# A change to a kernel

A Trainium2 kernel in raw Bass. Each change is traced through the code before it is run; then its result is given, and at the end why.

## The inputs

From the reference program:

~~~python
D_MODEL = 1024
BATCH = 1
SEQ = 256
DEPTH = 2
MEM_LEN = 256
EPS = 1e-6
D_FF = 2816
CONV_WIDTH = 3
CONV_CH = D_MODEL // 2
SWA_HEADS = 8
SWA_KV_HEADS = 2
SWA_HEAD_DIM = 64
WINDOW = 128
MOBA_HEADS = 8
MOBA_KV_HEADS = 4
MOBA_HEAD_DIM = D_MODEL // MOBA_HEADS
MOBA_BLOCK = 256
MOBA_TOPK = 3
MOBA_Q_CHUNK = 16
REL_BUCKETS = 32
REL_MAX_DIST = 128
REL_HEADS = SWA_HEADS
XA_HEADS = 4
XA_HEAD_DIM = 128
XA_W = XA_HEADS * XA_HEAD_DIM
N_EVEN = (DEPTH + 1) // 2
N_ODD = DEPTH // 2
SWA_Q_W = SWA_HEADS * SWA_HEAD_DIM
SWA_KV_W = SWA_KV_HEADS * SWA_HEAD_DIM
EVEN_IN = 3 * CONV_CH + SWA_Q_W + 2 * SWA_KV_W
EVEN_MIX = CONV_CH + SWA_Q_W
MOBA_Q_W = MOBA_HEADS * MOBA_HEAD_DIM
MOBA_KV_W = MOBA_KV_HEADS * MOBA_HEAD_DIM
ODD_IN = MOBA_Q_W + 2 * MOBA_KV_W
DEPTH_2 = 1
CHUNK = 64
D_PLE = 256
D_CONV = 512
CONV_WIDTH_2 = 31
N_HEADS_GLA = 4
D_GLA_K = 256
D_GLA_V = 512
HEAD_K = D_GLA_K // N_HEADS_GLA
HEAD_V = D_GLA_V // N_HEADS_GLA
GATE_RANK = 16
GATE_TAU = 16.0
def setup_inputs(seed=0):
    out = dict(first_inputs(seed))
    for name, value in second_inputs(seed + 1).items():
        if name != "x":
            out[name + "_2"] = value
    return out
def setup_inputs(seed=0):
    import zlib
    import numpy as np
    out = dict(_drawn_inputs(seed))
    spreads = {}
    factors = {'ffn1_norm': 3.516,
     'ev_sinks': 4.247,
     'xa_norm': 8.0,
     'mem_norm': 8.0,
     'ffn2_norm': 5.214,
     'conv_b_2': 3.878,
     'conv_ln_g_2': 3.096,
     'conv_ln_b_2': 8.0,
     'gate_b_2': 3.905,
     'gla_norm_2': 3.432,
     'ffn2_norm_2': 3.567,
     'ple_norm_2': 7.155}
    for name, (base, spread) in spreads.items():
        noise = np.random.default_rng([zlib.crc32(name.encode()), seed]).standard_normal(out[name].shape)
        drawn = base * np.exp(spread * noise) if base else spread * noise
        out[name] = __import__('jax').numpy.asarray(drawn.astype(out[name].dtype))
    for name, factor in factors.items():
        out[name] = (out[name] * factor).astype(out[name].dtype)
    return out
~~~

## The kernel

This version passes the check below. Parts that the changes do not touch are left out, as marked.

~~~python
from contextlib import ExitStack
import numpy as np
import concourse.bass as bass
from concourse import mybir
P = 128
T = 256
NT = T // P
D = 1024
KD = D // P
FF = 2816
UC = 256
NJ = FF // UC
HALF = 1024
SWA_GROUPS = [(0, [0, 1, 2, 3], 128), (0, [4, 5, 6, 7], 128)] + [(1, [h, h + 1], 256) for h in (0, 2, 4, 6)]
MOBA_GROUPS = SWA_GROUPS
XA_GROUPS = [(t, [h, h + 1], 256) for t in range(2) for h in (0, 2)]
# ... lines 17 to 22 stand in the diff
EPS = 1e-6
MASKED = -1e38
# ... lines 25 to 34 left out
VECTORS, COL_OF, _at = [], {}, 0
# ... lines 36 to 41 left out
    COL_OF[_name] = _at
# ... lines 43 to 54 left out
class Counter:
    def __init__(self, eng, sems):
        self.eng, self.sems, self.seen = eng, sems, {n: 0 for n in sems}
    def next(self, name, n=1):
        self.seen[name] += n
        self.eng.wait_ge(self.sems[name], self.seen[name])
    def skip(self, name, n):
        self.seen[name] += n
def build(nc, a, out):
    units = []
    def col_unit(w, c0):
        units.append((COLS, w.rearrange("(k p) f -> p k f", p=P)[:, :, c0:c0 + UC]))
    def row_unit(w, r0):
        units.append((ROWS, w[r0:r0 + UC, :].rearrange("(s p) n -> p s n", p=P)))
# ... lines 69 to 77 left out
    def ffn(gate, up, down):
        ffns.append((len(units), gate, up, down))
        ffn_units(gate, up, down)
# ... lines 81 to 83 left out
    def rows_of(w):
        for r in range(0, w.shape[0], UC):
            row_unit(w, r)
# ... lines 87 to 111 left out
    for c in (1024, 1280, 0, 512, 256, 768, 1536, 1792, 2048, 2304):
        col_unit(w, c)
    for r in (512, 768, 0, 256):
# ... lines 115 to 122 stand in the diff
        in_slot[u % RAW] += 32 if kind == PAIRED else 16
        landed.append(in_slot[u % RAW])
    with ExitStack() as ctx:
# ... lines 126 to 131 left out
        xT_hi = sb("xT_hi", [P, KD, T], F32R)
        xT_lo = sb("xT_lo", [P, KD, T], F32R)
# ... lines 134 to 143 left out
        ident = sb("ident", [P, P])
# ... lines 145 to 152 left out
        bank = ctx.enter_context(nc.psum_tensor("bank", [P, 8, 512], F32))
# ... lines 154 to 190 left out
        g_q, g_k = arena[:, 3200:3712], arena[:, 3712:4224]
# ... lines 192 to 208 left out
        p_out = arena[:, 7168:9216].rearrange("p (t d) -> p t d", t=NT)
        ple_gate = arena[:, 9216:11264].rearrange("p (t d) -> p t d", t=NT)
        def tap_diag(tile, j):
            hi, lo = (memT_hi, memT_lo) if tile == 2 else (yT_hi, yT_lo)
# ... lines 213 to 227 left out
        sem = {n: ctx.enter_context(nc.semaphore(n)) for n in names}
        raw_ready = [ctx.enter_context(nc.semaphore(f"raw_ready{i}")) for i in range(RAW)]
        block = ctx.enter_context(nc.Block())
        def d_bank(t, n):
            return bank[:, 4 + 2 * t + n, :]
        def raw_half(v):
            kind = units[v // 2][0]
            slot = raw[:, (v // 2) % RAW, :]
            hi, lo = w_hi[:, v % SPL, :], w_lo[:, v % SPL, :]
# ... lines 237 to 245 left out
        FFN_HALVES = 2 * 3 * NJ
# ... lines 247 to 249 left out
        def _(sp):
            def load(u, src, i=None):
# ... lines 252 to 258 left out
                elif kind == PAIRED:
                    for h in range(2):
                        dst = raw[:, slot, h * HALF:(h + 1) * HALF].rearrange("p (k c) -> p k c", k=KD)
                        sp.dma_start(dst, src[:, :, h, :]).then_inc(raw_ready[slot], 16)
                    return
                elif kind == ROWS:
                    dst = raw[:, slot, :].rearrange("p (s n) -> p s n", s=2)
                else:
                    dst = raw[:, slot, :].rearrange("p (k f) -> p k f", k=KD)
# ... lines 268 to 270 left out
            while u < len(units):
                if done < len(ffns) and u == ffns[done][0]:
                    _, gate, up, down = ffns[done]
# ... lines 274 to 298 left out
        def _(pool):
# ... lines 300 to 311 left out
            for b in range(32):
                lo, hi = 256 - starts[b + 1], 256 - starts[b]
# ... lines 314 to 329 left out
            for n, m in enumerate((conv_c[:, 0, :], conv_u, conv_c[:, 1, :], conv_u, conv_b[:, 0, :], conv_b[:, 1, :])):
                pool.wait_ge(sem["nat_sb"], 2 + n)
                m = m.rearrange("p (s t) -> p s t", s=2)
                pool.tensor_tensor(m, m, scale_row[:, None, :].to_broadcast([P, 2, T]), ALU.mult)\
                    .then_inc(sem["scaled"], 1)
            pool.wait_ge(sem["max_ready"], 6)
            pool.dma_start(bias[:, :, :].rearrange("p h c -> p (h c)"), bias_dram).then_inc(sem["bias_loaded"], 16)
            pool.wait_ge(sem["half_done"], 2 * ffns[3][0])
# ... lines 338 to 352 left out
            for tile in range(DVE_TILES, 4):
                hi, lo = (memT_hi, memT_lo) if tile == 2 else (yT_hi, yT_lo)
# ... lines 355 to 361 left out
            for n in range(2):
                pool.wait_ge(sem["nat_sb"], NAT_BEFORE_2 + 1 + 2 * n)
                m = glu[:, 2 * n:2 * n + 2, PAD:PAD + T]
                pool.tensor_tensor(m, m, scale_row[:, None, :].to_broadcast([P, 2, T]), ALU.mult)\
                    .then_inc(sem["scaled"], 1)
        N_GLA_CONST = 5 + 2 + 3
        @block.scalar
        def _(act):
            c = Counter(act, sem)
            v_next = [0]
            def split(i=None, v=None):
                v = v_next[0] if v is None else v
                if v >= n_half:
                    return
                slot = (v // 2) % RAW
                if v % 2 == 0:
                    need = landed[v // 2]
                    act.wait_ge(raw_ready[slot], need if i is None else need + 16 * LOOP_HALVES // 2 // RAW * i)
                if v >= SPL:
                    need = v - SPL + 1
                    act.wait_ge(sem["half_done"], need if i is None else need + LOOP_HALVES * i)
                src, hi, _ = raw_half(v)
                act.activation(hi, src, ACT.Copy).then_inc(sem["hi_ready"], 1)
                if i is None:
                    v_next[0] += 1
            def splits(n):
                for _ in range(n):
                    split()
            def mean_square(t, src=x, dst=mean_sq):
                if c.seen["mean_sq"]:
                    act.wait_ge(sem["mean_sq"], c.seen["mean_sq"])
                c.skip("mean_sq", 1)
                act.activation(junk, src[:, t, :], ACT.Square, scale=1.0 / 32,
# ... lines 395 to 402 stand in the diff
                        src = bank[:, 4 + k // 2, (k % 2) * T:(k % 2 + 1) * T]
                    else:
                        c.next("xT_psum")
                        src = bank[:, k, 0:T]
                    last = act.activation(hi[:, k, :], src, ACT.Copy, scale=gain_of(gain, k))
# ... lines 408 to 427 stand in the diff
                act.wait_ge(sem["gate_scaled"], plus(f.j0 + j + 1, 2))
# ... lines 429 to 432 left out
                act.activation(hid_hi[:, 2 * jb:2 * jb + 2, :], hidden[:, jb, :].rearrange("p (s t) -> p s t", s=2),
                               ACT.Copy).then_inc(sem["hidden_hi_ready"], 1)
# ... lines 435 to 446 left out
            def ffn():
                f = Ffn()
                f.v0, f.j0 = 2 * ffns[n_ffn[0]][0], NJ * n_ffn[0]
                assert v_next[0] == f.v0 + LEAD
                n_ffn[0] += 1
                ffn_step(f, 0)
                if n_ffn[0] == 1:
                    memory_norm()
                if n_ffn[0] == 6:
                    y_hi(1, lambda n: (yT_hi[:, 0:2, :], halves(bank[:, 5, :])))
                ffn_step(f, 1)
                with act.Fori(0, LOOPS) as i:
# ... lines 459 to 465 stand in the diff
                act.activation(dst, src, func).then_inc(sem["nat_sb"], 1)
            def evac_nat(n, dst, b, func=ACT.Copy):
                act.wait_ge(sem["half_done"], n)
# ... lines 469 to 471 left out
            def halves(m):
                return m.rearrange("p (s t) -> p s t", s=2)
            def softmax_exp(groups, sinks, scale=1.0, from_psum=False):
                for g, (t, heads, nk) in enumerate(groups):
                    c.next("max_ready")
                    for n in range(len(heads)):
                        m = 4 * g + n
                        dst = prob[:, g, n * nk:(n + 1) * nk]
# ... lines 480 to 493 left out
            def y_hi(n_banks, dst):
                for n in range(n_banks):
                    c.next("out_psum")
                    d, s = dst(n)
                    act.activation(d, s, ACT.Copy).then_inc(sem["y_hi_ready"], 1)
# ... lines 499 to 516 left out
            act.wait_ge(sem["half_done"], v + 6)
            for t in range(NT):
                last = act.activation(swa_v[:, t, :], bank[:, 3, t * P:(t + 1) * P], ACT.Copy,
                                      scale=rstd[:, t:t + 1])
# ... lines 521 to 543 left out
            splits(2)
# ... lines 545 to 551 stand in the diff
                splits(4)
                soft = softmax_exp(XA_GROUPS, False, 128.0 ** -0.5, from_psum=True)
                if kv:
                    mem_kv(4, lambda n: [next(soft) for _ in range(4 if n == 1 else 0)], (0, 1, 2))
                else:
                    for _ in soft:
# ... lines 558 to 564 stand in the diff
                    b = b0 + n % 2 if b0 == 6 else b0 + n
                    if n < 2:
                        evac(v + 2 + 2 * n, mem_k[:, 2 * n:2 * n + 2, :], b, src=halves(bank[:, b, :]))
# ... lines 568 to 585 left out
            for _ in soft:
                pass
# ... lines 588 to 594 stand in the diff
            norm("both")
            for t in range(NT):
                c.next("residual", 2)
# ... lines 598 to 613 left out
            act.activation(e_neg, g_cum, ACT.Exp, scale=-1.0 / 16).then_inc(sem["act_step"], 1)
# ... lines 615 to 617 left out
            act.activation(decay, decay_in, ACT.Exp, scale=1.0 / 16).then_inc(sem["act_step"], 1)
            c.next("act_step")
            for n in range(2):
                evac(v + 8 + 4 * n, glu[:, 2 * n:2 * n + 2, PAD:PAD + T], 1 + 2 * n, src=halves(bank[:, 1 + 2 * n, :]))
                splits(2)
                act.wait_ge(sem["proj_sb"], PROJ_BEFORE_2 + 4 + n)
                m = sig_b[:, 2 * n:2 * n + 2, :]
                act.activation(m, m, ACT.Sigmoid).then_inc(sem["nat_sb"], 1)
# ... lines 626 to 633 left out
            act.activation(k_nat, bank[:, 4, :], ACT.Copy).then_inc(sem["k_nat_ready"], 1)
# ... lines 635 to 648 left out
            for pair in (slice(0, 2), slice(2, 4)):
                c.next("ln_ready")
                for n in range(pair.start, pair.stop):
                    g, b = COL_OF["ln_g_2"] + n, COL_OF["ln_b_2"] + n
                    last = act.activation(conv_acc[:, n, :], centred[:, n, :], ACT.Silu, scale=cols[:, g:g + 1],
                                          bias=cols[:, b:b + 1])
# ... lines 655 to 678 stand in the diff
                mean_square(t)
        @block.vector
        def _(dve):
            c = Counter(dve, sem)
            v_next = [0]
# ... lines 684 to 686 left out
            def split(i=None, v=None):
                v = v_next[0] if v is None else v
                if v >= n_half:
                    return
                dve.wait_ge(sem["hi_ready"], v + 1 if i is None else v + 1 + LOOP_HALVES * i)
                src, hi, lo = raw_half(v)
                dve.tensor_tensor(lo, src, hi.bitcast(F32), ALU.subtract).then_inc(sem["lo_ready"], 1)
                if i is None:
                    v_next[0] += 1
            def splits(n):
                for _ in range(n):
                    split()
# ... lines 699 to 710 left out
            def rstd_of_both():
                c.next("mean_sq", 2)
# ... lines 713 to 720 stand in the diff
                        src = bank[:, 4 + k // 2, (k % 2) * T:(k % 2 + 1) * T]
                    else:
                        c.next("xT_hi_ready")
                        src = bank[:, k, 0:T]
                    last = dve.scalar_tensor_tensor(lo[:, k, :], src, gain_of(gain, k),
# ... lines 726 to 733 stand in the diff
                for t in range(NT):
                    last = dve.tensor_scalar(diag[:, t, :], ident[:, :], rstd[:, t:t + 1], None, ALU.mult)
                last.then_inc(sem["diag_ready"], 1)
            def final_norm():
                dve.wait_ge(sem["gain_loaded"], 16)
                for t in range(NT):
                    for n in range(2):
                        part = slice(n * 512, (n + 1) * 512)
                        dve.scalar_tensor_tensor(x[:, t, part], x[:, t, part], rstd[:, t:t + 1], gain_row[:, part],
                                                 ALU.mult, ALU.mult).then_inc(sem["residual"], 1)
# ... lines 744 to 749 left out
            def scaled(n, dst, b):
# ... lines 751 to 771 stand in the diff
                    scale_copy(4)
                both = scale_row[:, None, :].to_broadcast([P, 2, T])
                dve.wait_ge(sem["half_done"], plus(g_half + 2, LOOP_HALVES))
# ... lines 775 to 778 left out
                dve.wait_ge(sem["half_done"], plus(g_half + 4, LOOP_HALVES))
# ... lines 780 to 798 left out
            def ffn():
                f = Ffn()
                f.v0, f.j0 = 2 * ffns[n_ffn[0]][0], NJ * n_ffn[0]
                n_ffn[0] += 1
                ffn_step(f, 0)
                if n_ffn[0] == 1:
                    memory_norm()
                    for n in range(4):
                        c.next("bias_psum")
                        dve.tensor_copy(bias[:, 2 * n:2 * n + 2, :], halves(bank[:, 4 + n, :]))\
                            .then_inc(sem["bias_ready"], 1)
                if n_ffn[0] == 6:
                    y_lo(1, lambda n: (yT_lo[:, 0:2, :], halves(bank[:, 5, :]), yT_hi[:, 0:2, :]))
                ffn_step(f, 1)
                with dve.Fori(0, LOOPS) as i:
# ... lines 814 to 820 stand in the diff
                for g, (t, heads, nk) in enumerate(groups):
# ... lines 822 to 824 left out
                    if biased:
                        dst = prob[:, g, :].rearrange("p (h k) -> p h k", k=nk)
# ... lines 827 to 859 left out
            def y_lo(n_banks, dst):
                for n in range(n_banks):
                    c.next("y_hi_ready")
                    lo, src, hi = dst(n)
                    dve.tensor_tensor(lo, src, hi.bitcast(F32), ALU.subtract).then_inc(sem["y_lo_ready"], 1)
            def memory_norm():
# ... lines 866 to 873 left out
                link(dve.tensor_tensor(both_gains, cols[:, g:g + KD], bank[:, 7, T:T + KD], ALU.mult), "cols_ready")
                xT_los(COL_OF["mem"], memT_hi, memT_lo, by_bank=True)
# ... lines 876 to 885 stand in the diff
            dve.wait_ge(sem["sinks_loaded"], 16)
# ... lines 887 to 891 left out
            dve.wait_ge(sem["half_done"], v + 6)
            dve.tensor_tensor(swa_k, bank[:, 2, 0:T], scale_row[:, :], ALU.mult).then_inc(sem["proj_sb"], 1)
# ... lines 894 to 897 left out
            def conv(n):
                dve.wait_ge(sem["scaled"], 2 * n + 2)
# ... lines 900 to 930 left out
            for n in range(2):
                dve.wait_ge(sem["scaled"], 5 + n)
                dve.tensor_tensor(conv_y[:, n, :], conv_y[:, n, :], conv_b[:, n, :], ALU.mult)\
                    .then_inc(sem["conv_ready"], 1)
# ... lines 935 to 944 stand in the diff
                    scaled(v + 2 + 2 * n, q_sb[:, 2 * n:2 * n + 2, :], n)
                    splits(2)
                if kv:
                    splits(4)
                for _ in logits(XA_GROUPS, False, 128.0 ** -0.5, False):
                    pass
                for _ in normalise(XA_GROUPS, False):
                    pass
                if kv:
                    splits(2)
                probT_copies(XA_GROUPS, 1)
                y_lo(2, lambda n: (yT_lo[:, 0:4, n * P:(n + 1) * P], bank[:, n, :].rearrange("p (i q) -> p i q", i=4),
# ... lines 957 to 970 stand in the diff
                scaled(v + 2 + 2 * n, q_sb[:, 2 * n:2 * n + 2, :] if n < 4 else k_sb[:, 2 * n - 8:2 * n - 6, :], n)
# ... lines 972 to 991 left out
            y_lo(4, lambda n: (yT_lo[:, 4 * (n % 2):4 * (n % 2) + 4, (n // 2) * P:(n // 2 + 1) * P],
# ... lines 993 to 1012 stand in the diff
            for i in range(2):
                g = COL_OF["gate_b_2"] + i
# ... lines 1015 to 1029 left out
            dve.wait_ge(sem["proj_sb"], P1 + 3)
# ... lines 1031 to 1041 left out
            for n in range(2):
                dve.wait_ge(sem["nat_sb"], NAT_BEFORE_2 + 2 + 2 * n)
                dve.wait_ge(sem["scaled"], 6 + n + 1)
# ... lines 1045 to 1048 left out
            for n in range(DVE_TILES):
                b = COL_OF["conv_b_2"] + n
                dve.tensor_scalar(conv_acc[:, n, :], glu[:, n, 0:T], cols[:, w + n:w + n + 1], cols[:, b:b + 1],
                                  ALU.mult, ALU.add).then_inc(sem["conv_tap"], 1)
            def taps(lo, hi):
                with dve.Fori(lo, hi) as j:
                    for n in range(DVE_TILES):
                        dve.wait_ge(sem["conv_tap"], DVE_TILES * j + (n + 1 - DVE_TILES))
                        dve.scalar_tensor_tensor(conv_acc[:, n, :], glu[:, n, bass.ds(j, T)],
                                                 cols[:, bass.ds(4 * j + w + n, 1)], conv_acc[:, n, :],
                                                 ALU.mult, ALU.add).then_inc(sem["conv_tap"], 1)
# ... lines 1060 to 1063 left out
            for m, b in ((low_mask, 0), (up_mask, 2)):
                for h in range(2):
                    dst = score[:, h, :].rearrange("p (n t) -> p n t", n=4)
# ... lines 1067 to 1108 left out
            for pair in pairs:
                dve.tensor_tensor(centred[:, pair, :], centred[:, pair, :], ln_rstd[:, None, :].to_broadcast([P, 2, T]),
# ... lines 1111 to 1121 stand in the diff
                    part = slice(n * 512, (n + 1) * 512)
                    dve.wait_ge(sem["nat_sb"], NAT_BEFORE_2 + 8 + 2 + 2 * t + n + 1)
                    link(dve.tensor_tensor(ple_gate[:, t, part], ple_gate[:, t, part], p_out[:, t, part], ALU.mult))
                    dve.tensor_tensor(x[:, t, part], x[:, t, part], ple_gate[:, t, part], ALU.add)\
                        .then_inc(sem["residual"], 1)
# ... lines 1127 to 1132 left out
        def _(pe):
            c = Counter(pe, sem)
# ... lines 1135 to 1157 stand in the diff
                        last = products(dst[:, t, :], tuple(m[:, k, t * P:(t + 1) * P] for m in xs), w_cols(v, k),
                                        k == 0, k == KD - 1)
                last.then_inc(sem["half_done"], 1)
# ... lines 1161 to 1169 stand in the diff
                slot = v % SPL
                for t in range(NT):
# ... lines 1172 to 1175 left out
                last.then_inc(sem["half_done"], 2)
            def row_half(v, out_of, ys, tile, start, stop, i=None):
                split_ready(v, i)
                for t in range(NT):
                    for n in range(2):
# ... lines 1181 to 1226 stand in the diff
                    if j == NJ - 1:
                        last_rows(v, HID, 2 * (j % 2))
# ... lines 1229 to 1235 stand in the diff
                if n_ffn[0] == 1:
                    memory_and_vectors()
# ... lines 1238 to 1271 left out
            def memory_and_vectors():
# ... lines 1273 to 1278 left out
                pe.transpose(bank[:, 7, P:N_COLS], col_rows[0:n, 1, :], ident[0:n, 0:n]).then_inc(sem["vectors_psum"], 1)
# ... lines 1280 to 1282 left out
                for k in range(KD):
# ... lines 1284 to 1286 left out
                    if k % 2:
                        last.then_inc(sem["xT_psum"], 1)
# ... lines 1289 to 1303 left out
            pe.wait_ge(sem["first_gains_loaded"], 16)
# ... lines 1305 to 1315 stand in the diff
            natural(take(), bank[:, 3, 0:T].rearrange("p (t f) -> p t f", t=NT), X)
            col_unit(6, X)
# ... lines 1318 to 1334 left out
            for tile in (0, 1):
                row_half(take(), d_bank, Y, tile, False, False)
# ... lines 1337 to 1347 stand in the diff
                    c.next("nat_sb", 2)
                c.next("proj_sb", 2)
                score_groups(XA_GROUPS, lambda h, t: q_sb[:, h, t * P:(t + 1) * P], lambda h, nk: mem_k[:, h, :])
                if kv:
                    for b in (6, 7):
                        nat_unit(b, MEM)
                    c.next("nat_sb", 2)
                transpose_probs(XA_GROUPS)
                values(XA_GROUPS, lambda h, kb: mem_v[:, kb, h * P:(h + 1) * P],
                       lambda h, t: bank[:, t, h * P:(h + 1) * P], (3,))
# ... lines 1358 to 1372 stand in the diff
            c.next("nat_sb", 2)
# ... lines 1374 to 1381 left out
                   lambda h, t: bank[:, 4 + 2 * t + h // 4, (h % 4) * P:(h % 4 + 1) * P], (3, 7))
# ... lines 1383 to 1404 stand in the diff
                last = pe.matmul(bank[:, 7, i * T:(i + 1) * T], rank_w[:, i * P:(i + 1) * P], rank_x[:, :],
# ... lines 1406 to 1417 stand in the diff
            c.next("nat_sb", 4)
# ... lines 1419 to 1492 left out
            for tile in (0, 1):
                row_half(take(), d_bank, Y, tile, False, False)
# ... lines 1495 to 1508 stand in the diff
    from concourse.bass_utils import run_bass_kernel_spmd
# ... lines 1510 to 1519 left out
~~~

## The check

Each version is built for the chip and then run in the instruction-level simulator with its race detector on. The run must end, and the outputs must be finite and agree with the reference within bounds. A version can fail by a data race, a semaphore race, a deadlock, NaN or inf, wrong values, a read of memory that it has not written, or a refusal by the build. The simulator fills memory that was never written with NaN and refuses most reads of bytes that still belong to an earlier tile.

## Change 1, to the kernel above

~~~diff
--- before.py
+++ after.py
@@ -17,6 +17,7 @@
 PROJ_BEFORE_2 = 3 + 2 + 6 + 2
 NAT_BEFORE_2 = 7 + 4 + 2 + 4
 ACC_BEFORE_PLE = 3 * 11
+PLE_FIRST = 4
 RAW = 3
 SPL = 6
 LEAD = SPL - 1
@@ -115,8 +116,12 @@
         row_unit(a["w_out_2"][0], r)
     w = a["ffn2_w_in_2"][0]
     ffn(w[:, 0:FF], w[:, FF:2 * FF], a["ffn2_w_out_2"][0])
+    w = a["ple_w_gate_2"][0]
+    for r in (0, 256):
+        row_unit(w, r)
     rows_of(a["ple_w_proj_2"][0])
-    rows_of(a["ple_w_gate_2"][0])
+    for r in (512, 768):
+        row_unit(w, r)
     n_half = 2 * len(units)
     landed, in_slot = [], [0] * RAW
     for u, (kind, _) in enumerate(units):
@@ -395,8 +400,8 @@
                                accum_out=dst[:, t:t + 1]).then_inc(sem["mean_sq"], 1)
             def gain_of(gain, k):
                 return both_gains[:, k:k + 1] if gain == "both" else cols[:, gain + k:gain + k + 1]
-            def xT_his(gain, hi, by_bank=False):
-                for k in range(KD):
+            def xT_his(gain, hi, by_bank=False, ks=range(KD)):
+                for k in ks:
                     if by_bank:
                         if k % 2 == 0:
                             c.next("xT_psum")
@@ -408,20 +413,23 @@
                     if not by_bank or k % 2:
                         last.then_inc(sem["xT_hi_ready"], 1)
             def norm(gain, loaded=False):
-                if not loaded:
-                    c.next("residual", 2)
+                if loaded:
+                    xT_his(gain, xT_hi)
                     mean_square(0)
-                xT_his(gain, xT_hi)
-                if not loaded:
-                    c.next("residual", 2)
-                else:
-                    mean_square(0)
+                    mean_square(1)
+                    return
+                c.next("residual", 2)
+                mean_square(0)
+                xT_his(gain, xT_hi, ks=range(4))
+                c.next("residual", 2)
                 mean_square(1)
+                xT_his(gain, xT_hi, ks=range(4, KD))
+                split()
             def ffn_step(f, j, i=None):
                 g_half = f.v0 + (4 + 6 * (j - 1) if j else 0)
                 plus = (lambda k, n: k if i is None else k + n * i)
                 jb = j % 2
-                n_splits = 6 if 0 < j < NJ - 1 else (4 if j == 0 else 8)
+                n_splits = 6 if 0 < j < NJ - 1 else (4 if j == 0 else 7)
                 base = g_half + LEAD
                 for n in range(2):
                     split(i, base + n)
@@ -459,7 +467,7 @@
                     ffn_step(f, 2, i)
                     ffn_step(f, 3, i)
                 ffn_step(f, NJ - 1)
-                assert v_next[0] == f.v0 + FFN_HALVES + LEAD
+                assert v_next[0] == f.v0 + FFN_HALVES + LEAD - 1
             def evac(n, dst, b, func=ACT.Copy, src=None):
                 act.wait_ge(sem["half_done"], n)
                 src = bank[:, b, :] if src is None else src
@@ -545,7 +553,7 @@
             for n in range(2):
                 act.wait_ge(sem["conv_ready"], n + 1)
                 act.activation(yT_hi[:, 2 * n:2 * n + 2, :], halves(conv_y[:, n, :]), ACT.Copy).then_inc(sem["y_hi_ready"], 1)
-            splits(8)
+            splits(7)
             def cross(l, kv):
                 norm(COL_OF["xa"] + KD * l)
                 v = v_next[0] - LEAD
@@ -558,7 +566,7 @@
                         pass
                 probT_copies(XA_GROUPS, 0)
                 y_hi(2, lambda n: (yT_hi[:, 0:4, n * P:(n + 1) * P], bank[:, n, :].rearrange("p (i q) -> p i q", i=4)))
-                splits(6 if kv else 4)
+                splits(5 if kv else 3)
             def mem_kv(b0, between, split_after):
                 v = v_next[0] - LEAD
                 for n in range(4):
@@ -588,7 +596,7 @@
             probT_copies(MOBA_GROUPS, 0)
             y_hi(4, lambda n: (yT_hi[:, 4 * (n % 2):4 * (n % 2) + 4, (n // 2) * P:(n // 2 + 1) * P],
                                bank[:, 4 + n, :].rearrange("p (i q) -> p i q", i=4)))
-            splits(10)
+            splits(9)
             cross(1, False)
             norm(COL_OF["ffn2"] + KD)
             ffn()
@@ -655,24 +663,24 @@
                 last.then_inc(sem["act_step"], 1)
                 c.next("act_step")
                 act.activation(yT_hi[:, pair, :], conv_acc[:, pair, :], ACT.Copy).then_inc(sem["y_hi_ready"], 1)
-            splits(5)
+            splits(4)
             act.dma_start(p_in[:, :, :], a["p_2"][0, 0].rearrange("(t p) c -> p t c", p=P)).then_inc(sem["p_loaded"], 16)
             norm(COL_OF["ffn2_2"])
             ffn()
             norm(COL_OF["ple_2"])
             v = v_next[0] - LEAD
-            act.wait_ge(sem["half_done"], v + 2)
+            splits(10)
+            act.wait_ge(sem["half_done"], v + 2 + PLE_FIRST)
             for t in range(NT):
-                act.activation(p_out[:, t, :], bank[:, 2 * t:2 * t + 2, :].rearrange("p a c -> p (a c)"), ACT.Copy)\
+                act.activation(p_out[:, t, :], bank[:, 4 + 2 * t:6 + 2 * t, :].rearrange("p a c -> p (a c)"), ACT.Copy)\
                     .then_inc(sem["nat_sb"], 1)
-            splits(10)
             for t in range(NT):
                 for n in range(2):
                     if t == 1 and n == 1:
                         act.wait_ge(sem["half_done"], n_half)
                     else:
                         act.wait_ge(sem["acc_ready"], ACC_BEFORE_PLE + 2 * t + n + 1)
-                    act.activation(ple_gate[:, t, n * 512:(n + 1) * 512], d_bank(t, n), ACT.Sigmoid,
+                    act.activation(ple_gate[:, t, n * 512:(n + 1) * 512], bank[:, 2 * t + n, :], ACT.Sigmoid,
                                    scale=rstd[:, t:t + 1]).then_inc(sem["nat_sb"], 1)
             for t in range(NT):
                 c.next("residual", 2)
@@ -713,8 +721,8 @@
                 rsqrt(rstd, mean_sq, small[:, 4:6], small[:, 6:8])
             def gain_of(gain, k):
                 return both_gains[:, k:k + 1] if gain == "both" else cols[:, gain + k:gain + k + 1]
-            def xT_los(gain, hi, lo, by_bank=False):
-                for k in range(KD):
+            def xT_los(gain, hi, lo, by_bank=False, ks=range(KD)):
+                for k in ks:
                     if by_bank:
                         if k % 2 == 0:
                             c.next("xT_hi_ready")
@@ -726,8 +734,15 @@
                                                     hi[:, k, :].bitcast(F32), ALU.mult, ALU.subtract)
                     if not by_bank or k % 2:
                         last.then_inc(sem["xT_lo_ready"], 1)
-            def norm(gain):
-                xT_los(gain, xT_hi, xT_lo)
+            def norm(gain, loaded=False, scale=None, n_done=None):
+                if loaded:
+                    xT_los(gain, xT_hi, xT_lo)
+                else:
+                    xT_los(gain, xT_hi, xT_lo, ks=range(4))
+                    dve.wait_ge(sem["half_done"], n_done)
+                    residual_part(1, 1, scale)
+                    xT_los(gain, xT_hi, xT_lo, ks=range(4, KD))
+                    split()
                 rstd_of_both()
                 if gain == "both":
                     final_norm()
@@ -751,21 +766,19 @@
                 dve.wait_ge(sem["half_done"], n)
                 dve.tensor_tensor(dst, halves(bank[:, b, :]), scale_row[:, None, :].to_broadcast([P, 2, T]), ALU.mult)\
                     .then_inc(sem["proj_sb"], 1)
-            def add_residual(scale, n_done):
-                for t in range(NT):
-                    for n in range(2):
-                        if t == 1 and n == 1:
-                            dve.wait_ge(sem["half_done"], n_done)
-                        else:
-                            c.next("acc_ready")
-                        part = x[:, t, n * 512:(n + 1) * 512]
-                        dve.scalar_tensor_tensor(part, d_bank(t, n), scale, part, ALU.mult, ALU.add)\
-                            .then_inc(sem["residual"], 1)
+            def residual_part(t, n, scale):
+                part = x[:, t, n * 512:(n + 1) * 512]
+                dve.scalar_tensor_tensor(part, d_bank(t, n), scale, part, ALU.mult, ALU.add)\
+                    .then_inc(sem["residual"], 1)
+            def add_residual(scale):
+                for t, n in ((0, 0), (0, 1), (1, 0)):
+                    c.next("acc_ready")
+                    residual_part(t, n, scale)
             def ffn_step(f, j, i=None):
                 g_half = f.v0 + (4 + 6 * (j - 1) if j else 0)
                 plus = (lambda k, n: k if i is None else k + n * i)
                 jb = j % 2
-                n_splits = 6 if 0 < j < NJ - 1 else (4 if j == 0 else 8)
+                n_splits = 6 if 0 < j < NJ - 1 else (4 if j == 0 else 7)
                 base = g_half + LEAD
                 if j == 0:
                     split(i, base)
@@ -814,7 +827,8 @@
                     ffn_step(f, 2, i)
                     ffn_step(f, 3, i)
                 ffn_step(f, NJ - 1)
-                add_residual(0.5, f.v0 + FFN_HALVES)
+                add_residual(0.5)
+                return f.v0 + FFN_HALVES
             def halves(m):
                 return m.rearrange("p (s t) -> p s t", s=2)
             def logits(groups, sinks, scale, biased):
@@ -876,10 +890,10 @@
             dve.wait_ge(sem["first_gains_psum"], 1)
             link(dve.tensor_copy(cols[:, 0:16], bank[:, 7, 256:272]), "cols_ready")
             splits(2)
-            norm(COL_OF["ffn1"])
+            norm(COL_OF["ffn1"], loaded=True)
             splits(LEAD - 2)
-            ffn()
-            norm(COL_OF["mix"])
+            end = ffn()
+            norm(COL_OF["mix"], scale=0.5, n_done=end)
             v = v_next[0] - LEAD
             for n in range(2):
                 link(dve.memset(conv_v[:, n, 0:2], 0.0))
@@ -935,10 +949,11 @@
             split()
             y_lo(2, lambda n: (yT_lo[:, 2 * n:2 * n + 2, :], halves(conv_y[:, n, :]), yT_hi[:, 2 * n:2 * n + 2, :]))
             v = v_next[0] - LEAD
-            splits(9)
-            add_residual(1.0, v + 9)
-            def cross(l, kv):
-                norm(COL_OF["xa"] + KD * l)
+            splits(8)
+            add_residual(1.0)
+            end = v + 9
+            def cross(l, kv, end):
+                norm(COL_OF["xa"] + KD * l, scale=1.0, n_done=end)
                 v = v_next[0] - LEAD
                 scale_copy(7)
                 for n in range(2):
@@ -957,14 +972,15 @@
                                    yT_hi[:, 0:4, n * P:(n + 1) * P]))
                 v = v_next[0] - LEAD
                 rest = 6 if kv else 4
-                splits(rest)
-                add_residual(1.0, v + rest)
-            cross(0, True)
-            norm(COL_OF["ffn2"])
-            ffn()
-            norm(COL_OF["ffn1"] + KD)
-            ffn()
-            norm(COL_OF["mix"] + KD)
+                splits(rest - 1)
+                add_residual(1.0)
+                return v + rest
+            end = cross(0, True, end)
+            norm(COL_OF["ffn2"], scale=1.0, n_done=end)
+            end = ffn()
+            norm(COL_OF["ffn1"] + KD, scale=0.5, n_done=end)
+            end = ffn()
+            norm(COL_OF["mix"] + KD, scale=0.5, n_done=end)
             v = v_next[0] - LEAD
             scale_copy(7)
             for n in range(6):
@@ -993,20 +1009,20 @@
                                bank[:, 4 + n, :].rearrange("p (i q) -> p i q", i=4),
                                yT_hi[:, 4 * (n % 2):4 * (n % 2) + 4, (n // 2) * P:(n // 2 + 1) * P]))
             v = v_next[0] - LEAD
-            splits(10)
-            add_residual(1.0, v + 10)
-            cross(1, False)
-            norm(COL_OF["ffn2"] + KD)
-            ffn()
-            norm("both")
-            ffn()
-            norm(COL_OF["mix_2"])
+            splits(9)
+            add_residual(1.0)
+            end = cross(1, False, v + 10)
+            norm(COL_OF["ffn2"] + KD, scale=1.0, n_done=end)
+            end = ffn()
+            norm("both", scale=0.5, n_done=end)
+            end = ffn()
+            norm(COL_OF["mix_2"], scale=0.5, n_done=end)
             v = v_next[0] - LEAD
             scale_copy(7)
             dve.wait_ge(sem["half_done"], v + 2)
             dve.tensor_tensor(rank_x[:, :], bank[:, 0, 0:T], scale_row[:, :], ALU.mult).then_inc(sem["proj_sb"], 1)
             splits(2)
-            scaled(v + 4, halves(g_q), 5)
+            scaled(v + 4, halves(g_q), 1)
             link(dve.memset(glu[:, :, 0:PAD], 0.0))
             dve.wait_ge(sem["gla_const"], N_GLA_CONST)
             c.next("rank_psum")
@@ -1111,11 +1127,11 @@
                                   ALU.mult).then_inc(sem["ln_ready"], 1)
             split()
             y_lo(2, lambda n: (yT_lo[:, pairs[n], :], conv_acc[:, pairs[n], :], yT_hi[:, pairs[n], :]))
-            splits(5)
-            add_residual(1.0, v + 8)
-            norm(COL_OF["ffn2_2"])
-            ffn()
-            norm(COL_OF["ple_2"])
+            splits(4)
+            add_residual(1.0)
+            norm(COL_OF["ffn2_2"], scale=1.0, n_done=v + 8)
+            end = ffn()
+            norm(COL_OF["ple_2"], scale=0.5, n_done=end)
             splits(10)
             for t in range(NT):
                 for n in range(2):
@@ -1135,23 +1151,42 @@
             v_next = [0]
             def split_ready(v, i):
                 pe.wait_ge(sem["lo_ready"], v + 1 if i is None else v + 1 + LOOP_HALVES * i)
-            def products(dst, lhs, rhs, start, stop):
+            def products(dst, lhs, rhs, start, stop, shared=False):
                 for n, (l, r) in enumerate(((0, 0), (0, 1), (1, 0))):
-                    last = pe.matmul(dst, lhs[l], rhs[r], start=start and n == 0, stop=stop and n == 2)
+                    last = pe.matmul(dst, lhs[l], rhs[r], start=start and n == 0, stop=stop and n == 2,
+                                     skip_group_check=shared)
                 return last
             def w_cols(v, k, n=P):
                 return tuple(m[:, v % SPL, k * n:(k + 1) * n] for m in (w_hi, w_lo))
             def xk(xs, k):
                 return tuple(m[:, k, :] for m in xs)
             X, Y, MEM, HID = (xT_hi, xT_lo), (yT_hi, yT_lo), (memT_hi, memT_lo), (hid_hi, hid_lo)
-            def transposed(v, dst, xs, i=None, first=False):
+            def opening(parts, before_last=None, loaded=False):
+                for n, (v, dst, start) in enumerate(parts):
+                    split_ready(v, None)
+                    if n == 2 and not loaded:
+                        rest_of_x()
+                    for k in range(4):
+                        if n == 0:
+                            c.next("xT_lo_ready")
+                        products(dst, w_cols(v, k), xk(X, k), start and k == 0, False, shared=True)
+                for n, (v, dst, _) in enumerate(parts):
+                    if n == len(parts) - 1 and before_last is not None:
+                        before_last()
+                    for k in range(4, KD):
+                        if n == 0:
+                            c.next("xT_lo_ready")
+                        last = products(dst, w_cols(v, k), xk(X, k), False, k == KD - 1, shared=True)
+                    last.then_inc(sem["half_done"], 1)
+            def two_units(before_last=None):
+                opening([(take(), bank[:, n // 2, (n % 2) * T:(n % 2 + 1) * T], n % 2 == 0) for n in range(4)],
+                        before_last)
+            def transposed(v, dst, xs, i=None):
                 split_ready(v, i)
                 for k in range(KD):
-                    if first:
-                        c.next("xT_lo_ready")
                     last = products(dst, w_cols(v, k), xk(xs, k), k == 0, k == KD - 1)
                 last.then_inc(sem["half_done"], 1)
-            def natural(v, dst, xs, first=False):
+            def natural(v, dst, xs):
                 split_ready(v, None)
                 for t in range(NT):
                     for k in range(KD):
@@ -1161,9 +1196,9 @@
             def take():
                 v_next[0] += 1
                 return v_next[0] - 1
-            def col_unit(b, xs, first=False):
+            def col_unit(b, xs):
                 for f in range(2):
-                    transposed(take(), bank[:, b, f * T:(f + 1) * T], xs, first=first and f == 0)
+                    transposed(take(), bank[:, b, f * T:(f + 1) * T], xs)
             def nat_unit(b, xs):
                 v = take()
                 split_ready(take(), None)
@@ -1181,46 +1216,63 @@
                         last = products(out_of(t, n), tuple(m[:, tile, t * P:(t + 1) * P] for m in ys),
                                         w_cols(v, n, 512), start, stop)
                 last.then_inc(sem["half_done"], 1)
-            def last_rows(v, ys, tile):
+            def x_transposes(t, ks):
+                for k in ks:
+                    last = pe.transpose(bank[:, k, t * P:(t + 1) * P], x[:, t, k * P:(k + 1) * P], ident[:, :])
+                    if t == 1:
+                        last.then_inc(sem["xT_psum"], 1)
+            def rest_of_x():
+                c.next("residual")
+                x_transposes(0, (7,))
+                x_transposes(1, range(4, 8))
+            def last_rows(v, ys, tile, out_of=d_bank, final=False):
                 split_ready(v + 1, None)
-                for t in range(NT):
-                    for n in range(2):
-                        for s in range(2):
-                            last = products(d_bank(t, n), tuple(m[:, tile + s, t * P:(t + 1) * P] for m in ys),
-                                            w_cols(v + s, n, 512), False, s == 1)
-                            if t == 1 and n == 1:
-                                last.then_inc(sem["half_done"], 1)
-                        if not (t == 1 and n == 1):
-                            last.then_inc(sem["acc_ready"], 1)
+                def group(t, n, ss):
+                    for s in ss:
+                        last = products(out_of(t, n), tuple(m[:, tile + s, t * P:(t + 1) * P] for m in ys),
+                                        w_cols(v + s, n, 512), False, s == 1)
+                        if t == 1 and n == 1:
+                            last.then_inc(sem["half_done"], 1)
+                    if 1 in ss and not (t == 1 and n == 1):
+                        last.then_inc(sem["acc_ready"], 1)
+                group(0, 0, (0, 1))
+                group(0, 1, (0, 1))
+                if final:
+                    group(1, 0, (0, 1))
+                    group(1, 1, (0, 1))
+                    return
+                c.next("residual")
+                x_transposes(0, range(4))
+                group(1, 0, (0, 1))
+                c.next("residual")
+                x_transposes(0, (4, 5))
+                group(1, 1, (0,))
+                c.next("residual")
+                x_transposes(0, (6,))
+                x_transposes(1, range(4))
+                group(1, 1, (1,))
             def row_units(n_tiles, ys):
                 for tile in range(n_tiles - 2):
                     row_half(take(), d_bank, ys, tile, tile == 0, False)
                 last_rows(take(), ys, n_tiles - 2)
                 take()
-            def norm(loaded=False):
-                for t, ks in ((0, range(4)), (0, (4, 5)), (0, (6,)), (1, range(4)), (0, (7,)), (1, range(4, 8))):
-                    if not loaded and ks[0] in (0, 4, 6, 7) and (t, ks[0]) not in ((1, 0), (1, 4)):
-                        c.next("residual")
-                    for k in ks:
-                        last = pe.transpose(bank[:, k, t * P:(t + 1) * P], x[:, t, k * P:(k + 1) * P], ident[:, :])
-                        if t == 1:
-                            last.then_inc(sem["xT_psum"], 1)
             def scale_broadcast(b):
                 c.next("diag_ready")
                 pe.matmul(bank[:, b, 0:T], unit_sq[:, :], diag[:, :, :].rearrange("p t i -> p (t i)"), start=True,
                           stop=True).then_inc(sem["scale_psum"], 1)
             n_ffn = [0]
-            def ffn(late=False, first_up=None):
+            def ffn(late=False, first_up=None, loaded=False):
                 v0, j0 = 2 * ffns[n_ffn[0]][0], NJ * n_ffn[0]
                 n_ffn[0] += 1
                 assert v_next[0] == v0
+                def gate_up_dst(j, n):
+                    return bank[:, 2 * (j % 2) + n // 2, (n % 2) * T:(n % 2 + 1) * T]
                 def gate_up(j, i=None):
-                    v = v0 + (4 + 6 * (j - 1) if j else 0)
+                    v = v0 + 4 + 6 * (j - 1)
                     for n in range(4):
-                        if (j == 0 and n == 3 and not late) or (j == 1 and n == 1 and late):
+                        if j == 1 and n == 1 and late:
                             scale_broadcast(4)
-                        dst = bank[:, 2 * (j % 2) + n // 2, (n % 2) * T:(n % 2 + 1) * T]
-                        transposed(v + n, dst, X, i, first=j == 0 and n == 0)
+                        transposed(v + n, gate_up_dst(j, n), X, i)
                 def down(j, v, i=None):
                     ready = j0 + j + 1
                     pe.wait_ge(sem["hidden_lo_ready"], ready if i is None else ready + 2 * i)
@@ -1229,7 +1281,10 @@
                         return
                     for s in range(2):
                         row_half(v + s, d_bank, HID, 2 * (j % 2) + s, j == 0 and s == 0, False, i)
-                gate_up(0)
+                opening([(v0 + n, gate_up_dst(0, n), n % 2 == 0) for n in range(4)],
+                        None if late else lambda: scale_broadcast(4), loaded)
+                if late:
+                    c.skip("residual", 4)
                 if first_up is not None:
                     first_up()
                 gate_up(1)
@@ -1305,11 +1360,10 @@
             pe.transpose(bank[:, 7, 256:272], col_rows[0:16, 0, :], ident[0:16, 0:16]).then_inc(sem["first_gains_psum"], 1)
             c.next("cols_ready")
             pe.wait_ge(sem["x_loaded"], 16)
-            norm(loaded=True)
-            ffn()
-            norm()
-            col_unit(0, X, first=True)
-            col_unit(1, X)
+            for t in range(NT):
+                x_transposes(t, range(KD))
+            ffn(loaded=True)
+            two_units()
             v = take()
             transposed(v, bank[:, 2, 0:T], X)
             scale_broadcast(5)
@@ -1337,11 +1391,7 @@
             last_rows(take(), Y, 2)
             take()
             def cross(kv):
-                norm()
-                col_unit(0, X, first=True)
-                transposed(take(), bank[:, 1, 0:T], X)
-                scale_broadcast(7)
-                transposed(take(), bank[:, 1, T:2 * T], X)
+                two_units(lambda: scale_broadcast(7))
                 if kv:
                     for b in (4, 5):
                         col_unit(b, MEM)
@@ -1358,15 +1408,11 @@
                 c.next("y_lo_ready", 2)
                 row_units(4, Y)
             cross(True)
-            norm()
             ffn()
-            norm()
             ffn()
-            norm()
-            for b in range(6):
-                col_unit(b, X, first=b == 0)
-                if b == 1:
-                    scale_broadcast(7)
+            two_units(lambda: scale_broadcast(7))
+            for b in range(2, 6):
+                col_unit(b, X)
             for b in (6, 7):
                 nat_unit(b, X)
             c.next("proj_sb", 6)
@@ -1383,22 +1429,31 @@
             c.next("y_lo_ready", 4)
             row_units(8, Y)
             cross(False)
-            norm()
             ffn()
-            norm()
-            c.skip("residual", 4)
             ffn(late=True)
-            norm()
-            for half in range(2):
-                v = take()
-                split_ready(v, None)
-                for k in range(4 * half, 4 * half + 4):
-                    c.next("xT_lo_ready")
-                    last = products(bank[:, 0, 0:T], w_cols(v, k % 4), xk(X, k), k == 0, k == KD - 1)
+            rank_v = (take(), take())
+            q_v = (take(), take())
+            def rank_half(n, first_wait):
+                split_ready(rank_v[n], None)
+                for k in range(4 * n, 4 * n + 4):
+                    if first_wait:
+                        c.next("xT_lo_ready")
+                    last = products(bank[:, 0, 0:T], w_cols(rank_v[n], k % 4), xk(X, k), k == 0, k == KD - 1)
                 last.then_inc(sem["half_done"], 1)
-            transposed(take(), bank[:, 5, 0:T], X)
+            def q_part(n, ks):
+                split_ready(q_v[n], None)
+                for k in ks:
+                    last = products(bank[:, 1, n * T:(n + 1) * T], w_cols(q_v[n], k), xk(X, k), n == 0 and k == 0,
+                                    k == KD - 1, shared=True)
+                return last
+            rank_half(0, True)
+            q_part(0, range(4))
+            rest_of_x()
+            q_part(1, range(4))
+            rank_half(1, True)
+            q_part(0, range(4, KD)).then_inc(sem["half_done"], 1)
             scale_broadcast(7)
-            transposed(take(), bank[:, 5, T:2 * T], X)
+            q_part(1, range(4, KD)).then_inc(sem["half_done"], 1)
             c.next("proj_sb")
             pe.wait_ge(sem["rank_loaded"], 16)
             for i in range(2):
@@ -1406,12 +1461,13 @@
                                  start=True, stop=True)
             last.then_inc(sem["rank_psum"], 1)
             col_unit(6, X)
+            c.next("proj_sb")
             for b in (1, 2, 3, 4):
                 col_unit(b, X)
             c.next("decays")
             nat_unit(7, X)
             nat_unit(0, X)
-            c.next("proj_sb", 4)
+            c.next("proj_sb", 3)
             c.next("nat_sb", 4)
             nat_unit(1, X)
             nat_unit(2, X)
@@ -1495,14 +1551,28 @@
             c.next("y_lo_ready")
             last_rows(take(), Y, 2)
             take()
-            norm()
             ffn(first_up=transpose_p)
-            norm()
+            def gate_bank(t, n):
+                return bank[:, 2 * t + n, :]
+            for tile in range(4):
+                v = take()
+                split_ready(v, None)
+                for t in range(NT):
+                    for n in range(2):
+                        if tile == 0:
+                            c.next("xT_lo_ready")
+                        last = products(gate_bank(t, n), tuple(m[:, tile, t * P:(t + 1) * P] for m in X),
+                                        w_cols(v, n, 512), tile == 0, False)
+                last.then_inc(sem["half_done"], 1)
+                if tile == 1:
+                    rest_of_x()
             c.next("xT_lo_ready", 4)
             for tile in range(2):
-                row_half(take(), lambda t, n: bank[:, 2 * t + n, :], Y, tile, tile == 0, tile == 1)
-            c.next("xT_lo_ready", 4)
-            row_units(KD, X)
+                row_half(take(), d_bank, Y, tile, tile == 0, tile == 1)
+            for tile in (4, 5):
+                row_half(take(), gate_bank, X, tile, False, False)
+            last_rows(take(), X, 6, gate_bank, final=True)
+            take()
             assert v_next[0] == n_half
 def kernel(**inputs):
     import concourse.bacc as bacc
~~~

### Trace

**Step 1. Inventory.**
- Constants: `PLE_FIRST = 4`.
- Units: the `ple_w_gate_2` rows 0 and 256 now come before `ple_w_proj_2`, and rows 512 and 768 after it.
- ACT: `xT_his` takes `ks`. `norm` is cut into k 0–3 and 4–7 with one `split()` at its end. Seven splits replace eight in the last ffn step, and each pre-norm `splits` loses one. `p_out` moves to banks 4–7 and the gate to banks 0–3.
- DVE: `norm` takes `scale` and `n_done`, and performs residual part (1,1) and a `split()`. `add_residual` does three parts. `g_q` is read from bank 1.
- PE: new `opening`, `two_units`, `x_transposes`, `rest_of_x`, `rank_half` and `q_part`. `last_rows` carries transposes. The `proj_sb` waits become 1+1+3. The PLE tail is rewritten.

**Step 2. Do transposes inside `last_rows` hit banks still in use?** Accumulators (0,0), (0,1), (1,0), (1,1) are banks 4, 5, 6, 7.
- Residual wait 1 means bank 4 has been read and x[0,0:512] written. The transposes write banks 0–3 and read exactly that part.
- Wait 2 frees bank 5. k=4,5 write banks 4 and 5 and read x[0,512:768].
- Wait 3 frees bank 6. k=6 writes bank 6, and t=1 k 0–3 reads x[1,0:512].
- Bank 7 still holds an open group, and only `group(1, 1, (1,))` touches it.
- `rest_of_x` takes wait 4, after which k=7 may write bank 7.

Four waits match four increments. An open sum is never cleared, because `first_mm` clears bits only in its own bank.

**Step 3. Are banks 0–3 free at wait 1?** In ffn, `down` waits for `hidden_lo_ready`, after the gate and up evacuations. In attention, `y_lo_ready` precedes the row products. Residual (0,0) also lies behind DVE's splits, each needing ACT's `hi_ready`. The old overwrite of xT_hi is ordered too: ACT waits `xT_psum` from a transpose issued behind all X matmuls, and the Trainium skill's TensorE page says matmuls complete in program order.

**Step 4. Can the new residual waits deadlock against splits?** Let the next section begin at half w. `last_rows` starts with `half_done` = w-2. Before residual (0,0), DVE must split through w+3. ACT's split of w+3 needs (w+3)-6+1 = w-2, which is already there. One more split would need w-1, which comes only after `group(1, 1, (0,))`, behind two residual waits. Removing one split is therefore necessary. The counts:
- ffn: w=v0+66, base v0+63, seven splits reach v0+69 = w+3.
- conv: v+5+8 = v+13, w=v+9.
- cross: v+5+rest-1 gives w+4.
- MoBA: v+14, w=v+10.
- GLA loses one on both engines, with w=v+8.

ACT drops one at every matching place: 8→7, 6/4→5/3, 10→9, 5→4. The `split()` in each `norm` restores LEAD=5, so `assert v_next[0] == f.v0 + LEAD` holds, and the end assertion holds at LEAD-1. The positions of the seven splits inside `ffn_step` are partly left out.

**Step 5. Circular wait in the non-loaded norm?** ACT takes two residuals, `mean_square(0)`, then hi 0–3 on four `xT_psum` that PE gives before its final group. DVE does lo 0–3, then waits `n_done`. PE's final group needs no lo, so `half_done` arrives, and DVE adds part (1,1). PE meanwhile runs part 0 on lo 0–3, then part 1, then waits `split_ready` for w+2, already split, and reaches `rest_of_x`. ACT gets residual 4 and then hi 4–7. DVE's split of w+4 waits for ACT's split, which needs only w-1. `diag_ready` follows before PE's `scale_broadcast`. The chain closes.

**Step 6. PSUM flags in `opening`.** Part 0 writes bank 0 columns 0–255 with start at k=0, after lo of k=0 has left bank 0. Part 1 writes columns 256–511 without start. The bits are clear from part 0's start, so it overwrites, then accumulates. Parts 2 and 3 repeat this in bank 1, read out by lo 1. Between the passes only banks 4–7 receive starts. The second pass never starts. `half_done` still rises in v order. `scale_broadcast(4)` or `(7)` occurs after part 0 waited for lo 4–7. Whether `matmul` accepts `skip_group_check` is not shown by a printed line of the old code.

**Step 7. First ffn, loaded.** `xT_psum` gets eight increments from t=1. DVE's `norm(loaded=True)` does all eight lo, and its later splits complete halves 2–4. PE's part 2 waits for half 2 while DVE needs finished transposes and ACT's hi copies and mean squares. No cycle forms. `n == 2 and not loaded` skips `rest_of_x`.

**Step 8. The "both" norm.** DVE's `final_norm` overwrites x. PE's transposes are finished, since lo 4–7 depend on them, and ACT's squares are behind `mean_sq`. `final_norm` adds four residual increments, and `c.skip("residual", 4)` now sits after `opening`, so `rest_of_x` takes its own count. The next `last_rows` starts right.

**Step 9. GLA opening.** rank half 0 goes to bank 0 and increments to v+1. q part 0 then runs in bank 1 with start; `rest_of_x` uses 4–7; q part 1 has no start in bank 1. Rank half 1 gives v+2, q gives v+3 and v+4. DVE reads bank 0 at v+2 and bank 1 at v+4. Does `col_unit(1)` overwrite q? The added `c.next("proj_sb")` reaches increment 2, which is `scaled(v + 4, halves(g_q), 1)`; the sum 1+1+3 equals the old 1+4. Could DVE be held before that read? Its `splits(2)` need `half_done` of at most v+1, already given; the surrounding ACT lines 598–613 are left out.

**Step 10. PLE tail.** Tile 0 writes banks 0, 1, 2, 3 in turn, each after one more `xT_lo_ready`, so each bank's transpose has been read; each bank gets its own start. Tiles 0–3 match rows 0–511. `rest_of_x` after tile 1 waits for residual 4, which DVE issues right after lo 0–3, independent of these tiles. The next wait takes lo 4–7 before proj writes banks 4–7 with start. ACT reads them at v+6 = v+2+`PLE_FIRST`. Tiles 4–7 accumulate into 0–3 without start, their bits still set.

Halves total 4+2+2+2 = 10, meeting `n_half`. ACT's `splits(10)` now precedes the `p_out` read: five remain, and the last needs v+4, which PE's first four tiles give. `final=True` leaves no unmatched residual wait. `ACC_BEFORE_PLE` = 3·11 matches six ffns and five mixers; `nat_sb` order stays p_out twice, then gate four times.

**Step 11. Weighing.** No fault was found. The riskiest new access is the transposes into banks 4–6 beside the open group in bank 7, closed by the three `c.next("residual")` lines in `last_rows`. The remaining risks are the unseen split placement and the group-check option. The forecast is a pass.

Verdict before the run: it passes the check (chance of passing: 85 in 100).

### Result

The version passed the check. It also gave the right result on a Trainium2 chip.

## Why change 1 passed

A near version deadlocked:

~~~text
DeadlockException: Deadlock detected!
simulate(): machine quiescent with 56 timeline(s) still parked — deadlock:
  core 0 I-10308: parked on SemWait { wait: SyncWait { sync_type: semaphore, id: 129, ant_name: Some("residual"), wait_mode: sem_ge_imm, wait_value: Some(36), wait_reg: None }, receive_overhead_ns: 29 }
  core 0 I-1032
~~~

From that version to this one:

~~~diff
--- before.py
+++ after.py
@@ -1284,4 +1284,6 @@
                 opening([(v0 + n, gate_up_dst(0, n), n % 2 == 0) for n in range(4)],
                         None if late else lambda: scale_broadcast(4), loaded)
+                if late:
+                    c.skip("residual", 4)
                 if first_up is not None:
                     first_up()
@@ -1429,5 +1431,4 @@
             cross(False)
             ffn()
-            c.skip("residual", 4)
             ffn(late=True)
             rank_v = (take(), take())
~~~

The easiest place to break was PE's `residual` count around the "both" norm. By then eight sections have each given 4 increments, 32 in all. `final_norm` adds four more, 33 to 36, which PE never waits for one by one.

After that ffn's `last_rows`, PE has counted 31. `rest_of_x`, now inside `opening`, must wait for 32, which DVE posts with `residual_part(1, 1, scale)`. The line that keeps this right is `c.skip("residual", 4)` under `if late:`, placed after `opening`.

In the near version the skip stood before `ffn(late=True)`, so the same wait asked for 31+4+1 = 36. This is the message's `wait_value: Some(36)` on `residual`. Only the end of `final_norm` gives 36. `final_norm` runs after `xT_los(gain, xT_hi, xT_lo, ks=range(4, KD))`, which needs ACT's hi tiles. Those need the `xT_psum` increments from the transposes behind PE's wait, so the cycle closes.

The message prints the semaphore and value but not the engine; that the parked instruction is PE's is likely, from the count. The rule is from the code: where the producer of the skipped increments depends on work behind the wait for an earlier one, a skip may pass over them only after that earlier one has been waited for. Elsewhere, one split fewer before each `last_rows` that carries transposes and the ordered bank releases hold.

The trace in hindsight. Step 8 decided it: it saw that the skip after `opening` lets `rest_of_x` take its own count, though it gave no values (32 needed, 36 in the near version). Step 11 ranked the transposes beside the open group in bank 7 as riskier; the near version broke at the count instead. 

The result settles two open doubts: `skip_group_check` in step 6 is accepted, and the partly unseen placement of the seven splits in step 4 does not deadlock. Step 9 left ACT lines out of view; the passing run shows that they do not block the early read of `g_q`. The chip result was reported separately and also right.

To carry over. When a wait is moved across a counter's `skip`, recount the value it now asks for and check that the producer of that value does not depend on work behind the wait.
